# A change to a kernel

A Trainium2 kernel in raw Bass. Each change is traced through the code before it is run; then its result is given, and at the end why.

## The inputs

From the reference program:

~~~python
D_MODEL = 1024
BATCH = 1
SEQ = 256
DEPTH = 2
N_MIXERS = 2
SB_HEADS = 16
SB_HEAD_DIM = D_MODEL // SB_HEADS
Q_BLOCK = 128
D_RNN = (D_MODEL * 5) // 4
LRU_BLOCKS = 10
LRU_BLOCK_W = D_RNN // LRU_BLOCKS
CONV_W = 4
LRU_C = 8.0
D_FF = ((8 * D_MODEL // 3 + 127) // 128) * 128
N_SUB = 3
MACARON_W = 0.5
EPS = 1e-6
N_SB_LAYERS = (DEPTH + 1) // 2
N_LRU_LAYERS = DEPTH // 2
DEPTH_2 = 4
CHUNK = 64
N_MIXERS_2 = 3
MLA_HEADS = 16
QK_NOPE = 64
QK_ROPE = 32
V_HEAD = 64
Q_LORA = 384
KV_LORA = 256
ROPE_THETA = 10000.0
CONV_WIDTH = 31
POOL_WINDOWS = (2, 4, 8, 16)
POOL_GROUPS = len(POOL_WINDOWS)
D_FF_2 = 4 * D_MODEL
NORM_EPS = 1e-6
NEG_INF = -1e30
_first_inputs = second_inputs
_narrow_inputs = second_inputs
_drawn_inputs = setup_inputs
def setup_inputs(seed=0):
    out = dict(first_inputs(seed))
    for name, value in second_inputs(seed + 1).items():
        if name != "x":
            out[name + "_2"] = value
    return out
def setup_inputs(seed=0):
    import zlib
    import numpy as np
    out = dict(_drawn_inputs(seed))
    spreads = {}
    factors = {'lru_b_r': 4.537}
    for name, (base, spread) in spreads.items():
        noise = np.random.default_rng([zlib.crc32(name.encode()), seed]).standard_normal(out[name].shape)
        drawn = base * np.exp(spread * noise) if base else spread * noise
        out[name] = __import__('jax').numpy.asarray(drawn.astype(out[name].dtype))
    for name, factor in factors.items():
        out[name] = (out[name] * factor).astype(out[name].dtype)
    return out
~~~

## The kernel

This version passes the check below. Parts that the changes do not touch are left out, as marked.

~~~python
from contextlib import ExitStack
import numpy as np
import concourse.bass as bass
from concourse import mybir
F32 = mybir.dt.float32
F32R = mybir.dt.float32r
I32 = mybir.dt.int32
ALU = mybir.AluOpType
ACT = mybir.ActivationFunctionType
AX_X = mybir.AxisListType.X
P = 128
D = 1024
S = 256
KD = D // P
F1 = 2816
F2 = 4096
DR = 1280
NB = DR // P
HEADS, DH = 16, 64
NOPE, ROPE, VH = 64, 32, 64
QL, KVL = 384, 256
# ... lines 22 to 28 left out
MODC = 3 * D
KINDS = ["ffn1", "sb", "ffn1", "ffn1", "lru", "ffn1", "mla", "ffn2", "conv", "ffn2", "pool", "ffn2", "mla", "ffn2"]
# ... lines 31 to 34 left out
MODW = MODC // 2
ARENA = 2 * F2 // P * S
FIRSTS = 7
UNITS = KD * MODC // MODW
# ... lines 39 to 44 left out
class Counts:
# ... lines 46 to 49 left out
    def add(self, what, by):
        self.n[what] = self.get(what) + by
# ... lines 52 to 63 left out
def build(nc, t, out, stop=None):
    ctx = ExitStack()
    def sb(name, shape, dt=F32):
        return ctx.enter_context(nc.sbuf_tensor(name, shape, dt))
    def sem(name):
        return ctx.enter_context(nc.semaphore(name))
    with ctx:
# ... lines 71 to 74 left out
        mod_acc = sb("mod_acc", [P, MODC])
# ... lines 76 to 82 left out
        one1 = sb("one1", [P, P])
        tri = sb("tri", [P, P])
        mone = sb("mone", [P, P])
# ... lines 86 to 92 stand in the diff
        share = sb("share", [P, len(WINDOWS), PADP])
# ... lines 94 to 98 left out
        mv = sb("mv", [P, 14, 24])
# ... lines 100 to 105 stand in the diff
               ("mla_kv_norm_g_2", 4), ("conv_b_pw1_2", 16), ("conv_w_dw_2", 8 * WIDTH), ("conv_b_dw_2", 8),
# ... lines 107 to 169 left out
            v[n] for n in ("qf", "kf", "mvt", "cn", "cn_hi", "cn_lo", "unseen", "unseen_r"))
# ... lines 171 to 176 stand in the diff
        def feature(j):
# ... lines 178 to 181 left out
        bk = ctx.enter_context(nc.psum_tensor("bk", [P, 8, 512], F32))
# ... lines 183 to 189 left out
        mod_used = sem("mod_used")
# ... lines 191 to 196 stand in the diff
        rms_ready = sem("rms_ready")
# ... lines 198 to 286 left out
        kinds = KINDS
# ... lines 288 to 298 stand in the diff
            stages = stages[:stop]
        LAST_GROUP = max([0] + [h for z in stages for h in z["groups"]])
        st_pool = [z for z in stages if z["kind"] == "pool"]
        NPIECE = 2 * (stages[-1]["c"] + CHUNKS[stages[-1]["kind"]])
        act_base = [KD * (z["n"] + sum(y["kind"] == "conv" for y in stages[:z["n"]])) for z in stages]
        POST = ("mla", "ffn2", "conv", "pool")
        def after(n):
            return "first" if n == 0 else "final" if n == 6 else "post" if kinds[n - 1] in POST else "plain"
# ... lines 307 to 311 left out
        for st in stages:
# ... lines 313 to 316 left out
        def split(p):
# ... lines 318 to 329 left out
            if c < 2:
                n, wide, at, cw = 2, KVL + ROPE, h * 2 * (KVL + ROPE), KVL + 2 * ROPE
                e = KVL
            else:
                n, wide, at, cw = (2 - h) * 4, NOPE + ROPE, h * 8 * (NOPE + ROPE), P
# ... lines 335 to 338 left out
            return [(lambda o: o3(o)[:, :, 0:wide], lambda r: r3(r)),
                    (lambda o: o3(o)[:, :, wide:wide + f], lambda r: r3(r)[:, :, e + f:e + ROPE]),
                    (lambda o: o3(o)[:, :, wide + f:wide + ROPE], lambda r: r3(r)[:, :, e:e + f])]
        def sq_pair(q):
            return (sig, ev)[q // 2][:, q % 2, :, :]
# ... lines 344 to 350 stand in the diff
            return tmp[:, n, :] if n < KD else sig[:, 0, n - KD, :]
        def mod_of(g):
            return (t["mod_w"][g // 3], g % 3 * MODC) if g < 6 else (t["ada_w_2"][(g - 6) // 2], (g - 6) % 2 * MODC)
        def mod_bias(g):
            return col("mod_b", 24 * g, 24) if g < 6 else col("ada_b_2", 24 * (g - 6), 24)
        def is_free(eng, w, i=0):
            eng.wait_ge(bank_free[w % 2], w // 2 + 1 + i)
# ... lines 358 to 361 left out
        def job_banks(w, n=4, width=S):
            return bk[:, 4 * (w % 2):4 * (w % 2) + n, 0:width]
# ... lines 364 to 371 left out
        def _(sp):
# ... lines 373 to 393 left out
            for u in range(UNITS):
                if u >= FIRSTS:
                    sp.wait_ge(mod_used, 2 + u - FIRSTS + 1)
# ... lines 397 to 464 left out
        def _(pool):
            k = Counts()
            def mod_half(g, r, h):
                w, at = mod_of(g)
                pool.wait_ge(mod_used, UNITS * g + 2 * r + h + 1)
                pool.dma_start(mod_raw[:, h, :].unsqueeze(1),
                               w.rearrange("(k p) m -> p k m", p=P)[:, bass.ds(r, 1),
                                   at + h * MODW:at + (h + 1) * MODW]).then_inc(mod_landed[h], 16)
            def mod_load(g, r):
                for h in range(2):
                    mod_half(g, r, h)
            def mod_unit(g, u):
                if u < UNITS:
                    mod_half(g, u // 2, u % 2)
                elif g < LAST_GROUP:
                    mod_half(g + 1, 0, u - UNITS)
            def mod_next(g, r):
                if r < KD:
# ... lines 483 to 498 stand in the diff
                                   hid_hi[:, tiles(pair, width), :].bitcast(F32), ALU.subtract).then_inc(hid_ready, 1)
            def gate_row(g):
                pool.wait_ge(mod_ready, g + 1)
# ... lines 502 to 507 left out
            pool.memset(ident[:, :], 0.0).then_inc(pool_step, 1)
# ... lines 509 to 531 left out
            for st in stages:
# ... lines 533 to 535 left out
                if st["kind"] == "ffn2":
                    g, n = st["groups"], st["hid"]
# ... lines 538 to 554 stand in the diff
                    pool.memset(unseen[:, 0:64], 1.0)
                    pool.memset(unseen[:, P + 64:2 * P], HIDE)
                    pool.memset(unseen[:, P + 320:P + 384], HIDE).then_inc(late_made, 1)
# ... lines 558 to 566 stand in the diff
                        for tap in range(WIDTH):
# ... lines 568 to 573 stand in the diff
                elif st["kind"] == "pool":
                    for buf in (ph, pa, pb):
# ... lines 576 to 581 left out
                    for q in range(4):
                        pool.wait_ge(pp_ready, q + 1)
                        pool.tensor_tensor(a_lo[:, 2 * q:2 * q + 2, :], pp[:, 2 * q:2 * q + 2, :],
# ... lines 585 to 602 stand in the diff
                    own_keys = sb_m[:, :].rearrange("p (b q) -> p b q", q=P)[:, 0:3:2, :]
                    pool.affine_select(out=own_keys, in_=own_keys, compare_op=ALU.is_gt, fill=HIDE, base=0,
# ... lines 605 to 615 stand in the diff
                            .then_inc(ix_ready, 1)
                    for n in range(NB):
# ... lines 618 to 623 left out
        def _(act):
# ... lines 625 to 645 left out
            def partly(i, o, bias=None):
                act.wait_ge(ss_ready, k.get("ss"))
                act.wait_ge(pre_ready, k.get("pre"))
                act.activation(st_[:, o:o + 1], st_[:, i:i + 1], ACT.Identity, scale=1.0 / D,
                               bias=eps_col[:, 0:1] if bias is None else st_[:, bias:bias + 1]).then_inc(pre_ready, 1)
                k.add("pre", 1)
            def tokens_inverse(i, o, bias=None):
# ... lines 653 to 655 left out
                act.activation(st_[:, 16 + n % 4:17 + n % 4], st_[:, i:i + 1], ACT.Ln, scale=1.0 / D,
                               bias=eps_col[:, 0:1] if bias is None else st_[:, bias:bias + 1]).then_inc(logs_ready, 1)
                act.wait_ge(logs_ready, n + 1)
                act.activation(st_[:, o:o + 1], st_[:, 16 + n % 4:17 + n % 4], ACT.Exp, scale=-0.5).then_inc(inv_ready, 1)
# ... lines 660 to 681 left out
                        tokens_inverse(3, 21, 10)
# ... lines 683 to 691 stand in the diff
                w = stages[g]["w"]
                made = 4 * sum(kd != "pool" for kd in kinds[:g])
                for j in range(KD):
# ... lines 695 to 699 left out
                    if kind == "pool":
                        act.wait_ge(xt_ready, KD * g + j // 2 * 2 + 2)
                        act.activation(ph[:, j, PADP:], turned_x(w, j), ACT.Identity, bias=shift, scale=gain).then_inc(h_ready, 1)
                    elif j % 4 < 2:
                        act.wait_ge(xt_ready, KD * g + j // 2 * 2 + 2)
                        act.activation(a_hi[:, j, :], turned_x(w, j), ACT.Identity, bias=shift, scale=gain).then_inc(ahi_ready, 1)
                        act.activation(feature(j), turned_x(w, j), ACT.Identity, bias=shift, scale=gain).then_inc(f_act, 1)
# ... lines 707 to 740 left out
            def heads_out(n, bank=4):
                if n >= 0 and n % 2 == 0 and n // 2 < HEADS // 2:
                    act.wait_ge(o_done, k.next("o") + 1)
                    act.activation(a_hi[:, n // 2, :], bk[:, bank + n // 2 % 2, 0:S], ACT.Copy).then_inc(ohi_ready, 1)
# ... lines 745 to 748 left out
            act.activation(lsp[:, 0, :], col("lru_lambda", 0, NB), ACT.Abs).then_inc(cact_ready, 1)
            act.wait_ge(cact_ready, 1)
            act.activation(lsp[:, 1, :], lsp[:, 0, :], ACT.Exp, scale=-1.0).then_inc(cact_ready, 1)
            pieces(0, 2)
            for st in stages:
# ... lines 754 to 768 left out
                act.wait_ge(mod_ready, g + 1)
# ... lines 770 to 792 left out
                elif st["kind"] == "mla":
# ... lines 794 to 835 left out
                    scale = (NOPE + ROPE) ** -0.5
# ... lines 837 to 839 left out
                    for m in range(HEADS // 2 + 4):
                        if m < HEADS // 2:
# ... lines 842 to 844 left out
                            for n in (2 * m, 2 * m + 1):
                                for a in range(2):
                                    s = slice(P * a, P + 2 * P * a)
                                    ins = act.activation(two(mp, m)[:, n % 2, s], bk[:, 2 * (m % 2) + n % 2, s], ACT.Exp,
                                                         bias=low[:, n, a:a + 1], scale=scale,
# ... lines 850 to 863 left out
                elif st["kind"] == "conv":
                    for b in range(4):
                        pieces(p + 4 + 4 * b, p + 8 + 4 * b)
                        is_done(act, c + 1 + 2 * b)
                        for e in range(2):
                            ins = act.activation(sig[:, b % 2, e, :], job_banks(w + b)[:, e, :], ACT.Sigmoid,
                                                 bias=col("conv_b_pw1_2", KD + 2 * b + e))
                        ins.then_inc(csig_ready, 1)
                    def diagonals(n):
                        if n - CONV_DVE >= DIAGS:
                            act.wait_ge(dw_done, n - CONV_DVE - DIAGS + 1)
                        for tap in range(WIDTH):
                            ins = act.activation(diag[:, (n - CONV_DVE) % DIAGS, tap, :], ident[:, :], ACT.Copy,
                                                 scale=col("conv_w_dw_2", KD * tap + n))
                        ins.then_inc(diag_act, 1)
                    def filtered(n):
                        act.wait_ge(dw_done, n - CONV_DVE + 1)
                        act.activation(cacc[:, n, :], job_banks(w + 4)[:, n - CONV_DVE, :], ACT.Identity,
                                       bias=col("conv_b_dw_2", n)).then_inc(conv_act, 1)
# ... lines 883 to 932 left out
                elif st["kind"] == "sb":
                    for b in range(4):
                        pieces(p + 4 + 4 * b, p + 8 + 4 * b)
                        is_done(act, c + 2 + 2 * b)
                        act.activation(qk[:, 4 * b:4 * b + 4, :], job_banks(w + b), ACT.Copy,
                                       scale=DH ** -0.5 if b < 2 else 1.0).then_inc(bank_free[(w + b) % 2], 1)
# ... lines 939 to 948 left out
                    for m in range(HEADS // 2 + 3):
                        if m < HEADS // 2:
# ... lines 951 to 957 left out
                            act.activation(two(sb_l, m), two(sb_l, m), ACT.Ln, bias=1.0).then_inc(l_ready, 1)
                        if 1 <= m <= HEADS // 2:
# ... lines 960 to 962 left out
                            act.activation(two(sb_w, m - 1), z_banks(m - 1), ACT.Exp).then_inc(e_ready, 1)
# ... lines 964 to 968 left out
                elif st["kind"] == "lru":
                    for b in range(5):
# ... lines 971 to 982 left out
                        for n in range(max(first - NB, 0), first + 4 - NB):
# ... lines 984 to 986 left out
                            act.activation(lxc[:, n, :], lxb[:, n, 0:S], ACT.Identity,
                                           bias=col("lru_conv_b", n), scale=col("lru_conv_w", n)).then_inc(xc_first, 1)
# ... lines 989 to 1006 left out
        def _(pe):
            k = Counts()
            pe.sem_inc(piece_used, OPS)
            def piece(p, i, ready, xs, kt, outs, first, last):
                pe.wait_ge(lo_ready, 2 * RAWS + p + 1 + 8 * i)
                n = 2
                for r in range(n):
                    if ready is not None:
                        pe.wait_ge(*ready(kt + r))
# ... lines 1016 to 1034 left out
            def by_token(w):
                def go(wh, wl, xh, xl, first, last):
                    for b in range(2):
                        o = job_banks(w, 2, 512)[:, b, :]
                        s = slice(P * b, P * b + P)
                        pe.matmul(o, xh[:, s], wh, start=first, stop=False)
                        pe.matmul(o, xh[:, s], wl, start=False, stop=False)
# ... lines 1042 to 1052 stand in the diff
                pe.wait_ge(lo_ready, 2 * RAWS + p + 1)
                for b, a, e in CUTS[2:]:
# ... lines 1055 to 1065 left out
            def keep_busy(bank, n):
                for _ in range(n):
                    pe.matmul(bank[:, 0:P], one1[:, :], one1[:, :], start=True, stop=True)
# ... lines 1069 to 1109 left out
            def gate_up(c, w, i, second=None, act_from=None):
                is_free(pe, w, i)
                for q in range(4):
                    p = 2 * c + q
                    pe.wait_ge(lo_ready, 2 * RAWS + p + 1 + 8 * i)
                    for r in range(4):
                        f = q % 2 * 4 + r
                        if act_from is not None and q == 0 and f == 0:
                            first_feature([(job_banks(w)[:, m, :], *(z[:, p % OPS, P * m:P * m + P] for z in (w_hi, w_lo)))
                                           for m in range(2)], act_from)
                            continue
                        if act_from is not None and q < 2:
                            pe.wait_ge(act_ready, act_from + f + 1)
                        for m in range(2):
                            o = job_banks(w)[:, q // 2 * 2 + m, :]
                            wh, wl = (z[:, p % OPS, 256 * r + P * m:256 * r + P * m + P] for z in (w_hi, w_lo))
                            pe.matmul(o, wh, a_hi[:, f, :], start=(f == 0), stop=False)
                            pe.matmul(o, wh, a_lo[:, f, :], start=False, stop=False)
                            ins = pe.matmul(o, wl, a_hi[:, f, :], start=False, stop=(f == KD - 1))
                    ins.then_inc(piece_used, 1)
                    if second is not None and q == 1:
                        second()
# ... lines 1132 to 1143 left out
            def head_out(h, v, wt, ready, bank=4):
                m, r = h // 2, slice(DH * (h % 2), DH * (h % 2) + DH)
                pe.wait_ge(*ready)
# ... lines 1147 to 1153 left out
                if h == HEADS - 1:
                    k.add("oact", HEADS // 2)
            def turn(w, blocks):
                is_free(pe, w)
                for j, b in enumerate(blocks):
                    r = b.shape[0]
# ... lines 1160 to 1175 stand in the diff
            pe.wait_ge(loaded, 16 * NLOADS)
            turn(0, [rows[0:min(P, NROW - P * j), j, :] for j in range(NPT)])
            turned()
# ... lines 1179 to 1182 left out
            pe.matmul(bk[:, 2, 0:S], one1[0:1, :], pos_f[:, :], start=True, stop=True).then_inc(rope_in, 1)
            mod_sum(0, 0)
            turned()
            pe.wait_ge(rope_read, 1)
            for st in stages:
# ... lines 1188 to 1198 stand in the diff
                act_in = lambda f: (act_ready, nq + f + 1)
                first_in = lambda f: act_in(f) if f else (ahi_ready, KD * k.get("ahi") + 1)
                if st["kind"] == "ffn2":
                    first_gate_up(c, w, nq, early(g))
                    turned()
                    gate_up(c + 2, w + 1, 0)
                    with pe.Fori(1, 4) as i:
# ... lines 1206 to 1212 stand in the diff
                    def by_columns(w, starts):
                        def go(p, r, f, xs, first, last):
                            wh, wl = (z[:, p % OPS, :] for z in (w_hi, w_lo))
                            xh, xl = (z(f) for z in xs)
# ... lines 1217 to 1292 left out
                    for m in range(HEADS // 2 + 3):
# ... lines 1294 to 1304 left out
                        if 2 <= m < HEADS // 2 + 2:
# ... lines 1306 to 1309 left out
                            for e in range(2):
                                for a in range(3):
                                    ins = pe.transpose(bk[:, 4 + e, P * a:P * a + P],
                                                       two(mp, h)[:, e, P * a:P * a + P], ident[:, :])
                            ins.then_inc(pt_done, 1)
                        if m >= 3:
                            h = m - 3
                            for e in range(2):
# ... lines 1318 to 1324 stand in the diff
                    gate_up(c + 2, w + 1, 0)
                    with pe.Fori(1, 2) as i:
                        for b in range(2):
                            gate_up(c + 2 * b, w + b, i)
# ... lines 1329 to 1341 left out
                    for n in range(CONV_DVE, KD):
# ... lines 1343 to 1350 left out
                        for tap in range(WIDTH):
                            ins = pe.matmul(job_banks(w + 4)[:, n - CONV_DVE, :], diag[:, (n - CONV_DVE) % DIAGS, tap, :],
                                            cu[:, n, tap:tap + S], start=(tap == 0), stop=(tap == WIDTH - 1))
                        ins.then_inc(dw_done, 1)
# ... lines 1355 to 1361 stand in the diff
                        if q % 2 == 0:
                            is_free(pe, w + q // 2)
# ... lines 1364 to 1375 left out
                elif st["kind"] == "ffn1":
                    first_gate_up(c, w, nq, early(g))
                    turned()
                    gate_up(c + 2, w + 1, 0)
                    with pe.Fori(1, 4) as i:
# ... lines 1381 to 1390 stand in the diff
                            job(c + 2 * b, w + b, i, A, 0, KD, first_in if i + b == 0 else None,
                                by_feature(w, nq) if i + b == 0 else None)
                            turned()
# ... lines 1394 to 1398 left out
                    for m in range(HEADS // 2 + 2):
# ... lines 1400 to 1419 left out
                        if m >= 2:
                            for e in range(2):
# ... lines 1422 to 1428 stand in the diff
                        turned()
# ... lines 1430 to 1432 left out
                    for n in range(NB):
# ... lines 1434 to 1436 left out
                        pe.matmul(bk[:, n % 8, 0:S], lw[:, n, :], lxc[:, n, :], start=True, stop=True)
                        pe.matmul(bk[:, n % 8, S:2 * S], lw[:, NB + n, :], lxc[:, n, :], start=True, stop=True)\
# ... lines 1439 to 1445 stand in the diff
            dve.sem_inc(lo_ready, 2 * RAWS)
            dve.sem_inc(mod_used, 2)
# ... lines 1448 to 1463 left out
            def mod_add(g, r, h):
# ... lines 1465 to 1469 left out
                else:
                    src = mod_raw[:, h, :]
                    dve.wait_ge(mod_landed[h], 16 * (UNITS // 2 * (g - 1) + r + 1))
# ... lines 1473 to 1478 stand in the diff
                                         in1=a, op0=ALU.mult, op1=ALU.add).then_inc(mod_used, 1)
            def turn_in(dst, w, n):
                dve.wait_ge(turn_done, k.next("turn") + 1)
                dve.tensor_copy(dst, job_flat(w, n)).then_inc(turn_read, 1)
            def mod_finish(g, w):
                dve.wait_ge(turn_done, k.next("turn") + 1)
                dve.tensor_tensor(mv[:, g, :], mod_out(w), mod_bias(g), ALU.add).then_inc(turn_read, 1)
                dve.wait_ge(turn_read, k.get("turn"))
                gain = col("norm_g", 8 * g, 8) if g < 6 else col("norm_g_2", 16 * (g - 6), 8)
                dve.scalar_tensor_tensor(out=mv_a[:, g, :], in0=mv[:, g, 8:16], scalar=1.0, in1=gain,
                                         op0=ALU.add, op1=ALU.mult)
                gate = mv[:, g, 16:24]
                if g >= 6:
                    ins = dve.tensor_tensor(mv_g[:, g, :], gate, col("norm_g_2", 16 * (g - 6) + 8, 8), ALU.mult)
                elif g % 3 == 1:
                    ins = dve.tensor_scalar(mv_g[:, g, :], gate, 1.0, None, ALU.add)
                else:
                    ins = dve.tensor_scalar(mv_g[:, g, :], gate, 1.0, 0.5, ALU.add, ALU.mult)
                ins.then_inc(mod_ready, 1)
            def inverse():
                s = k.get("rms") % 2
                dve.wait_ge(rms_ready, k.next("rms") + 1)
                return inv[:, s, :]
            def final_norm():
                dve.wait_ge(row_in, 16)
                for b in range(2):
                    dve.wait_ge(inv_ready, k.next("inv") + 1)
# ... lines 1506 to 1509 left out
            def tokens_normed(g):
                o = 20 if after(g) == "plain" else 22
                for b in range(2):
                    dve.wait_ge(inv_ready, k.next("inv") + 1)
                    for a, e in ((0, 512), (512, 1024)) if b == 0 else ((0, 256), (256, 512), (512, 1024)):
                        dve.tensor_scalar(xt[:, b, a:e], x[:, b, a:e], st_[:, o + b:o + b + 1], None, ALU.mult)\
                            .then_inc(xn_ready, 1)
# ... lines 1517 to 1524 stand in the diff
                    if j < KD and j % 4 >= 2 and kind != "pool":
                        dve.wait_ge(xt_ready, KD * g + j // 2 * 2 + 2)
                        dve.tensor_scalar(feature(j), turned_x(w, j), mv_a[:, g, j:j + 1], mv[:, g, j:j + 1],
                                          ALU.mult, ALU.add).then_inc(f_dve, 1)
# ... lines 1529 to 1541 left out
            def gated(g, w, i):
                b, a, e = CUTS[i]
                y = y_bank(w, b, a, e)
                if kinds[g] == "conv":
                    u = conv_y[:, b, a:e]
                    dve.tensor_tensor(u, y, conv_bias[:, a:e], ALU.add).then_inc(u_ready, 1)
                    dve.wait_ge(u_ready, k.next("u") + 1)
                    y = u
                if kinds[g] == "pool":
                    u = pool_y[:, b, a:e]
                    own_wait(own(dve.tensor_tensor(u, y, pool_bias[:, a:e], ALU.add)))
# ... lines 1553 to 1558 left out
            def added(g, i):
                b, a, e = CUTS[i]
                dve.wait_ge(t_ready, 4 * g + i + 1)
                dve.tensor_tensor(x[:, b, a:e], x[:, b, a:e], xt[:, b, a:e], ALU.add).then_inc(x_ready, 1)
            def first_half(g, w, c):
# ... lines 1564 to 1567 left out
                if kinds[g] not in POST:
# ... lines 1569 to 1574 stand in the diff
                    else:
                        is_done(dve, c)
                    gated(g, w, i)
                    if kinds[g] not in POST:
                        added(g, i)
            def post(g):
                for b in range(2):
                    dve.wait_ge(inv_ready, k.next("inv") + 1)
                    dve.wait_ge(t_ready, 4 * g + 4)
                    for h in range(2):
                        s = slice(512 * h, 512 * h + 512)
                        dve.scalar_tensor_tensor(out=x[:, b, s], in0=xt[:, b, s], scalar=st_[:, 20 + b:21 + b],
                                                 in1=x[:, b, s], op0=ALU.mult, op1=ALU.add).then_inc(x_ready, 1)
# ... lines 1588 to 1602 left out
            own_wait(own(dve.tensor_scalar(r, u, 2.0, None, ALU.add)))
# ... lines 1604 to 1606 left out
            own_wait(own(dve.tensor_scalar(s, r2, 1.0 / 17, 1.0 / 15, ALU.mult, ALU.add)))
            for d in (13, 11, 9, 7, 5, 3, 1):
                own_wait(own(dve.tensor_tensor(s, s, r2, ALU.mult)))
                own_wait(own(dve.tensor_scalar(s, s, 1.0 / d, None, ALU.add)))
            own_wait(own(dve.scalar_tensor_tensor(out=s, in0=s, scalar=2.0, in1=r, op0=ALU.mult, op1=ALU.mult)))
            own_wait(own(dve.tensor_scalar(r, col("lru_lambda", 0, NB), -1.0, 0.0, ALU.mult, ALU.max)))
            own_wait(own(dve.tensor_tensor(s, s, r, ALU.add)))
# ... lines 1614 to 1616 left out
            own_wait(own(dve.tensor_copy(rcol[:, :], bk[:, 0, 0:2])))
            ang, tr, red = rs[:, 0, :], rs[:, 1, :], rs[:, 2, :]
            dve.tensor_scalar(ang, bk[:, 2, 0:S], rcol[:, 0:1], None, ALU.mult).then_inc(rope_read, 1)
# ... lines 1620 to 1635 left out
            for st in stages:
# ... lines 1637 to 1833 left out
                elif st["kind"] == "ffn1":
# ... lines 1835 to 1841 left out
                    def two_jobs(i):
                        for b in range(2):
                            for h in range(2):
                                pieces(p + 4 + 4 * b + 2 * h, p + 6 + 4 * b + 2 * h, i)
                                mod_add(st["groups"][0], 2 * i + b, h)
                            product(w + b, c + 2 + 2 * b, b, n + 2 * i + b, i)
                    two_jobs(0)
                    with dve.Fori(1, 4) as i:
# ... lines 1850 to 1860 stand in the diff
                        for u in range(6 - m):
                            pieces(p + 48 + 12 * m + 2 * u, p + 50 + 12 * m + 2 * u)
                            if u < 6 - 2 * m:
                                v = 5 + 7 * m + u + (m == 0 and u > 2)
# ... lines 1865 to 1870 stand in the diff
                            first_half(g, w + 11, c + 28)
                elif st["kind"] == "sb":
# ... lines 1873 to 1876 left out
                    for m in range(HEADS // 2 + 3):
                        heads_out(2 * (m - 3), 6)
                        if m < HEADS // 2:
# ... lines 1880 to 1882 left out
                            dve.scalar_tensor_tensor(out=two(sb_s, m), in0=z_banks(m), scalar=0.0, in1=two(sb_l, m),
                                                     op0=ALU.max, op1=ALU.add).then_inc(sp_ready, 1)
# ... lines 1885 to 1891 left out
                elif st["kind"] == "lru":
# ... lines 1893 to 1911 left out
                    for n in range(NB):
                        own_wait(step[n])
                        dve.scalar_tensor_tensor(out=lri[:, n, 0, :], in0=lri[:, n, 0, :], scalar=1.0,
                                                 in1=lru_t(n), op0=ALU.add, op1=ALU.mult).then_inc(v_ready, 1)
# ... lines 1916 to 1952 left out
~~~

## The check

Each version is built for the chip and then run in the instruction-level simulator with its race detector on. The run must end, and the outputs must be finite and agree with the reference within bounds. A version can fail by a data race, a semaphore race, a deadlock, NaN or inf, wrong values, a read of memory that it has not written, or a refusal by the build. The simulator fills memory that was never written with NaN and refuses most reads of bytes that still belong to an earlier tile. The race detector takes semaphore waits and drains, with what follows from them, as order. Queue order serves between TensorE's matmuls and transposes, except in the row-tile case below; on another engine it does not order a compute instruction's write after an earlier compute instruction's read, whatever the distance. It also counts as data races, when nothing orders them, two engines on one PSUM bank and 32-partition quadrant, reads included; two matmuls from different row tiles of one tiling mode into one bank and quadrant; and two Pool instructions in which different Q7 cores both read or both write the same 16 partitions, the cores being counted from each operand's start partition. A wait on an engine's compute instruction covers its earlier compute instructions. Most reads of SBUF or PSUM bytes last written under another tensor's name are refused, padding included.

## Change 1, to the kernel above

~~~diff
--- before.py
+++ after.py
@@ -86,7 +86,7 @@
         ident = sb("ident", [P, P])
         eps_col = sb("eps_col", [P, 1])
         lsp = sb("lsp", [P, 6, NB])
-        rms = sb("rms", [P, 2, S])
+        rms = sb("rms", [P, 1, S])
         inv = sb("inv", [P, 2, S])
         rope = sb("rope", [P, S])
         rcol = sb("rcol", [P, 2])
@@ -100,6 +100,7 @@
         mv_a = sb("mv_a", [P, 14, KD])
         st_ = sb("st", [P, 32])
         mv_g = sb("mv_g", [P, 14, KD])
+        mod_row = sb("mod_row", [MODC // P, P])
         vec = [("mod_b", 2 * 72), ("norm_g", 48), ("c", 8),
                ("lru_conv_w", 40), ("lru_conv_b", 10), ("lru_b_r", 10), ("lru_b_i", 10), ("lru_lambda", 10),
                ("c_2", 8), ("ada_b_2", 4 * 48), ("norm_g_2", 4 * 4 * 8), ("mla_q_norm_g_2", 6),
@@ -171,6 +172,7 @@
         mp = place([("under_mp", [P, 2 * HEADS * S + 2 * D], F32), ("mp", [P, 6, 384], F32)])["mp"]
         mpt = tmp[:, 0:6, :].rearrange("p k s -> p (k s)").rearrange("p (n q) -> p n q", q=384)
         gate_rows = nc.dram_tensor("gate_rows", (len(KINDS), D), F32).ap()
+        folds = nc.dram_tensor("folds", (2, P, MODC), F32).ap()
         xt = tmp[:, :, :].rearrange("p (b k) s -> p b (k s)", b=2)
         gate = sig[:, :, :, :].rearrange("p a b s -> p (a b s)")
         spare = ev[:, :, :, :].rearrange("p a b s -> p (a b s)")
@@ -191,6 +193,7 @@
         turn_done = sem("turn_done")
         turn_read = sem("turn_read")
         mod_ready = sem("mod_ready")
+        fold_done = sem("fold_done")
         sq_ready = sem("sq_ready")
         log_ready = sem("log_ready")
         mean_done = sem("mean_done")
@@ -288,11 +291,14 @@
         CHUNKS = {"ffn1": 34, "sb": 16, "lru": 16, "mla": 14, "ffn2": 32, "conv": 12, "pool": 1}
         WJOBS = {"ffn1": 13, "sb": 8, "lru": 7, "mla": 12, "ffn2": 10, "conv": 7, "pool": 2}
         PAIRS = {"ffn1": 11, "ffn2": 16}
+        STEPS = 9
         GROUPS = {"ffn1": 2, "sb": 1, "mla": 1, "ffn2": 1}
         stages, c, w, hid, grp = [], 0, 0, 0, 1
         for n, kind in enumerate(kinds):
             groups = list(range(grp, min(grp + GROUPS.get(kind, 0), len(kinds))))
             late = stages[-1]["groups"][-1] if n and stages[-1]["groups"] else None
+            if "pool" in kinds[n - 1:n + 1] and n:
+                late = stages[9]["groups"][-1] if kind != "pool" else None
             stages.append(dict(kind=kind, n=n, c=c, w=w, hid=hid, groups=groups, late=late, nth=kinds[:n].count(kind)))
             c, w, hid, grp = c + CHUNKS[kind], w + WJOBS[kind], hid + PAIRS.get(kind, 0), grp + len(groups)
         if stop is not None:
@@ -344,7 +350,7 @@
         def sq_of(j):
             return sq_pair(j // 2)[:, j % 2, :]
         def mod_out(w):
-            return bk[:, 4 * (w % 2) + 1, S:S + MODC // P]
+            return bk[:, 4 * (w % 2) + 3, S:S + MODC // P]
         MEAN_CONV = 2 * sum(z["kind"] == "mla" for z in stages[:8]) + 1
         X_END = 4 * len(kinds) + 4
         def lru_t(n):
@@ -483,16 +489,25 @@
                     mod_load(g, r)
                 elif g < LAST_GROUP:
                     mod_load(g + 1, 0)
-            def mod_rest(g, beside=None):
-                with pool.Fori(0, 3) as i:
-                    for b in range(2):
-                        mod_load(g, 2 * i + b + 1)
-                        if beside is not None:
-                            beside(i, b)
-                for b in range(2):
-                    mod_next(g, 7 + b)
-                    if beside is not None:
-                        beside(3, b)
+            def fold(g, i):
+                if g is None:
+                    return
+                if i == 0:
+                    pool.wait_ge(mod_used, 2 + UNITS * (g + 1))
+                    if g > 1:
+                        pool.wait_ge(fold_done, 16 * STEPS * (g - 1))
+                    pool.dma_start(folds[g % 2], mod_acc[:, :]).then_inc(fold_done, 16)
+                    return
+                pool.wait_ge(fold_done, 16 * (STEPS * (g - 1) + i))
+                if i == STEPS - 1:
+                    pool.wait_ge(mod_ready, g)
+                    pool.dma_start(mod_row[:, :], folds[g % 2, 0].rearrange("(j p) -> j p", p=P)).then_inc(fold_done, 16)
+                    return
+                n = P >> i
+                wide = min(MODW, n * MODC // 16)
+                flat = folds[g % 2].rearrange("k f -> (k f)")
+                upper, lower = (flat[a * MODC:(a + n) * MODC].rearrange("(q f) -> q f", f=wide) for a in (0, n))
+                pool.dma_start(upper, lower, accum_op=ALU.add, max_dma_last_dim=4 * MODW).then_inc(fold_done, 16)
             def hid_low(n, pair, slot, width=2):
                 pool.wait_ge(hhi_ready, n + 1)
                 pool.tensor_tensor(hid_lo[:, tiles(pair, width), :], ev[:, slot, :, :],
@@ -538,17 +553,19 @@
                     def two_low(i, b):
                         for e in range(2):
                             hid_low(n + 4 * i + 2 * b + e, 4 * i + 2 * b + e, e)
-                    with pool.Fori(0, 4) as i:
+                    for i in range(4):
                         for b in range(2):
                             two_low(i, b)
                             if g and b == 1:
                                 mod_load(g[0], i + 1)
+                            fold(st["late"], 2 * i + b + 1)
                     gate_tile(st["n"])
                     if g:
                         for r in range(5, KD):
                             mod_next(g[0], r)
                     if g:
                         mod_next(g[0], KD)
+                        fold(g[0], 0)
                 elif st["kind"] == "mla":
                     pool.memset(unseen[:, :], 0.0).then_inc(pool_step, 1)
                     pool.wait_ge(pool_step, k.next("pstep") + 3)
@@ -558,9 +575,12 @@
                     for r in range(1, KD + 1):
                         if st["groups"]:
                             mod_next(st["groups"][0], r)
+                        fold(st["late"], r)
                         if r == 5:
                             is_done(pool, st["c"] + 10)
                             gate_tile(st["n"])
+                    if st["groups"]:
+                        fold(st["groups"][0], 0)
                 elif st["kind"] == "conv":
                     pool.memset(cu[:, :, 0:WIDTH - 1], 0.0).then_inc(cu_zero, 1)
                     for n in range(CONV_DVE, CONV_ACT):
@@ -568,6 +588,8 @@
                             ins = pool.tensor_scalar(diag[:, (n - CONV_DVE) % DIAGS, tap, :], ident[:, :],
                                                      col("conv_w_dw_2", KD * tap + n), None, ALU.mult)
                         ins.then_inc(diag_ready, 1)
+                    for i in range(1, STEPS):
+                        fold(st["late"], i)
                     pool.wait_ge(ln_ready, 1)
                     gate_tile(st["n"])
                     pool.dma_start(conv_bias[:, :], whole_row(t["conv_b_pw2_2"])).then_inc(row_in, 16)
@@ -585,18 +607,28 @@
                                            a_hi[:, 2 * q:2 * q + 2, :].bitcast(F32), ALU.subtract).then_inc(act_ready, 2)
                 elif st["kind"] == "ffn1":
                     g, n = st["groups"][0], st["hid"]
-                    mod_rest(g, lambda i, b: hid_low(n + 2 * i + b, 2 * i + b, b))
+                    for j in range(KD):
+                        mod_next(g, j + 1)
+                        hid_low(n + j, j, j % 2)
+                        fold(st["late"], j + 1)
+                    fold(g, 0)
                     for b in range(3):
                         if b:
                             mod_next(g + 1, b)
                         hid_low(n + 8 + b, 8 + b, b % 2)
+                        fold(g, b + 1)
                     gate_tile(st["n"])
                     if st["n"] == 5:
                         pool.wait_ge(hid_ready, 2 + n + 11)
                         pool.dma_start(spare, whole_row(t["final_norm_g"])).then_inc(row_in, 16)
-                    for r in range(3, KD):
+                    for i in (4, 5, 6):
+                        fold(g, i)
+                    mod_next(g + 1, 3)
+                    for i in (7, 8):
+                        fold(g, i)
+                    for r in range(4, KD + 1):
                         mod_next(g + 1, r)
-                    mod_next(g + 1, KD)
+                    fold(g + 1, 0)
                 elif st["kind"] == "sb":
                     pool.memset(sb_m[:, :], 0.0).then_inc(pool_step, 1)
                     pool.wait_ge(pool_step, 3 + k.next("pstep"))
@@ -605,11 +637,15 @@
                                        pattern=[[0, 2], [1, P]], channel_multiplier=-1).then_inc(later_made, 1)
                     for r in range(1, KD + 1):
                         mod_next(st["groups"][0], r)
+                        fold(st["late"], r)
                         if r == 2:
                             is_done(pool, st["c"] + 2)
                             gate_tile(st["n"])
+                    fold(st["groups"][0], 0)
                 elif st["kind"] == "lru":
                     pool.memset(lxb[:, :, 0:TAPS - 1], 0.0).then_inc(xb_zero, 1)
+                    for i in range(1, STEPS):
+                        fold(st["late"], i)
                     for n in range(NB):
                         pool.wait_ge(ri_ready, n + 1)
                         pool.tensor_tensor(lri[:, n, 1, :], lri[:, n, 1, :], lxc[:, n, :], ALU.mult)\
@@ -683,9 +719,9 @@
             def inverse_root(bank, scale):
                 act.wait_ge(mean_done, k.next("mean") + 1)
                 n = k.next("root")
-                act.activation(rms[:, n % 2, :], bank, ACT.Ln, bias=eps_col[:, 0:1], scale=scale).then_inc(log_ready, 1)
+                act.activation(rms[:, 0, :], bank, ACT.Ln, bias=eps_col[:, 0:1], scale=scale).then_inc(log_ready, 1)
                 act.wait_ge(log_ready, n + 1)
-                act.activation(inv[:, n % 2, :], rms[:, n % 2, :], ACT.Exp, scale=-0.5).then_inc(rms_ready, 1)
+                act.activation(inv[:, n % 2, :], rms[:, 0, :], ACT.Exp, scale=-0.5).then_inc(rms_ready, 1)
             def root(w, scale=1.0):
                 inverse_root(job_flat(w, S), scale)
             def a_high(g, kind, p):
@@ -1042,11 +1078,13 @@
                         ins = pe.matmul(o, xl[:, s], wh, start=False, stop=last)
                     return ins
                 return go
-            def job(c, w, i, xs, kt0, kts, ready, outs=None, tail=None):
+            def job(c, w, i, xs, kt0, kts, ready, outs=None, tail=None, beside=None):
                 is_free(pe, w, i)
                 n = (kts + 1) // 2
                 for q in range(n if tail is None else n - 1):
                     piece(2 * c + q, i, ready, xs, kt0 + 2 * q, outs or by_feature(w), q == 0, q == n - 1)
+                    if beside is not None and q == n // 2:
+                        mod_sum(beside, w - 1)
                 if tail is not None:
                     last_piece(2 * c + n - 1, w, xs, kt0 + 2 * n - 2)
             def last_piece(p, w, xs, kt):
@@ -1160,16 +1198,18 @@
                     ins = pe.transpose(job_flat(w, 2048)[:, P * j:P * j + r], b, ident[0:r, 0:r])
                 ins.then_inc(turn_done, 1)
                 k.add("turn", 1)
-            def mod_sum(g, w, a=0, b=MODC // P):
-                if a == 0:
-                    is_free(pe, w)
-                    pe.wait_ge(mod_used, 2 + UNITS * (g + 1))
-                for j in range(a, b):
-                    ins = pe.matmul(mod_out(w)[:, j:j + 1], mod_acc[:, P * j:P * j + P], one1[:, 0:1],
-                                    start=True, stop=True)
-                if b == MODC // P:
-                    ins.then_inc(turn_done, 1)
-                    k.add("turn", 1)
+            def mod_sum(g, w):
+                is_free(pe, w)
+                if g == 0:
+                    pe.wait_ge(mod_used, 2 + UNITS)
+                    for j in range(MODC // P):
+                        ins = pe.matmul(mod_out(w)[:, j:j + 1], mod_acc[:, P * j:P * j + P], one1[:, 0:1],
+                                        start=True, stop=True)
+                else:
+                    pe.wait_ge(fold_done, 16 * STEPS * g)
+                    ins = pe.transpose(mod_out(w), mod_row[:, :], ident[0:MODC // P, 0:MODC // P])
+                ins.then_inc(turn_done, 1)
+                k.add("turn", 1)
             def turned():
                 pe.wait_ge(turn_read, k.get("turn"))
             pe.wait_ge(consts, 1)
@@ -1188,11 +1228,10 @@
                 c, w, g = st["c"], st["w"], st["n"]
                 A = (y_hi, y_lo)
                 H = (lambda f: hid_hi[:, f, :], lambda f: hid_lo[:, f, :])
-                if st["late"]:
-                    mod_sum(st["late"], w)
-                elif g:
+                if g:
+                    turned()
                     is_free(pe, w)
-                    keep_busy(job_banks(w)[:, 3, :], 16 if after(g) == "post" else 6)
+                    keep_busy(job_banks(w)[:, 3, :], 16 if after(g) == "post" else 8)
                 turn_x(w)
                 turned()
                 nq = act_base[g]
@@ -1206,7 +1245,7 @@
                         for b in range(2):
                             gate_up(c + 2 * b, w + b, i)
                     job(c + 16, w + 8, 0, H, 0, F2 // P, lambda f: (hid_ready, 2 + st["hid"] + f // 2 + 1), by_token(w + 8))
-                    job(c + 24, w + 9, 0, H, 0, F2 // P, None, by_token(w + 9), tail=True)
+                    job(c + 24, w + 9, 0, H, 0, F2 // P, None, by_token(w + 9), tail=True, beside=st["late"])
                 elif st["kind"] == "mla":
                     C = (lambda f: cn_hi[:, f, :], lambda f: cn_lo[:, f, :])
                     nc_ = 3 * st["nth"]
@@ -1318,7 +1357,7 @@
                                 head_out(2 * h + e, mvt, mpt[:, 2 * (h % 2) + e, :], (pt_ready, m0 + h + 1), 6)
                     pe.wait_ge(oact_ready, k.get("oact"))
                     job(c + 10, w + 10, 0, A, 0, KD, None, by_token(w + 10))
-                    job(c + 12, w + 11, 0, A, 0, KD, None, by_token(w + 11), tail=True)
+                    job(c + 12, w + 11, 0, A, 0, KD, None, by_token(w + 11), tail=True, beside=st["late"])
                 elif st["kind"] == "conv":
                     first_gate_up(c, w, nq, early(g))
                     turned()
@@ -1355,7 +1394,7 @@
                     part_mean((2, 3, 6, 7))
                     y_mean(w + 6)
                     job(c + 8, w + 5, 0, A, 0, KD, lambda f: (act_ready, nq + KD + f + 1), by_token(w + 5))
-                    job(c + 10, w + 6, 0, A, 0, KD, None, by_token(w + 6), tail=True)
+                    job(c + 10, w + 6, 0, A, 0, KD, None, by_token(w + 6), tail=True, beside=st["late"])
                 elif st["kind"] == "pool":
                     pe.wait_ge(lo_ready, 2 * RAWS + 2 * c + 2)
                     for q in range(4):
@@ -1381,10 +1420,10 @@
                         for b in range(2):
                             gate_up(c + 2 * b, w + b, i)
                     for b in range(8, 11):
-                        gate_up(c + 2 * b, w + b, 0, second=(lambda: mod_sum(st["groups"][0], w + 9)) if b == 8 else None)
+                        gate_up(c + 2 * b, w + b, 0, second=(lambda: mod_sum(st["late"], w + 10)) if b == 9 and st["late"] else None)
                         turned()
                     job(c + 22, w + 11, 0, H, 0, 22, lambda f: (hid_ready, 2 + st["hid"] + f // 2 + 1), by_token(w + 11))
-                    job(c + 28, w + 12, 0, H, 0, 22, None, by_token(w + 12), tail=True)
+                    job(c + 28, w + 12, 0, H, 0, 22, None, by_token(w + 12), tail=True, beside=st["groups"][0])
                 elif st["kind"] == "sb":
                     for i in range(2):
                         for b in range(2):
@@ -1422,7 +1461,7 @@
                                 head_out(2 * (m - 2) + e, vt, two(sb_w, m - 2)[:, e, :], (e_ready, m - 1), 6)
                     pe.wait_ge(oact_ready, HEADS // 2)
                     job(c + 12, w + 6, 0, A, 0, KD, None, by_token(w + 6))
-                    job(c + 14, w + 7, 0, A, 0, KD, None, by_token(w + 7), tail=True)
+                    job(c + 14, w + 7, 0, A, 0, KD, None, by_token(w + 7), tail=True, beside=st["late"])
                 elif st["kind"] == "lru":
                     for b in range(5):
                         job(c + 2 * b, w + b, 0, A, 0, KD, first_in if b == 0 else None, by_feature(w, nq) if b == 0 else None)
@@ -1439,7 +1478,7 @@
                             .then_inc(ri_done, 1)
                     pe.wait_ge(ri_ready, NB)
                     job(c + 10, w + 5, 0, A, 0, NB, lambda f: (lact_ready, f + 1), by_token(w + 5))
-                    job(c + 13, w + 6, 0, A, 0, NB, None, by_token(w + 6), tail=True)
+                    job(c + 13, w + 6, 0, A, 0, NB, None, by_token(w + 6), tail=True, beside=st["late"])
         @block.vector
         def _(dve):
             k = Counts()
@@ -1473,6 +1512,8 @@
                 dve.wait_ge(mod_used, UNITS * g + 2 * r + h + 1)
                 a = mod_acc[:, h * MODW:(h + 1) * MODW]
                 if isinstance(r, int) and r == 0:
+                    if g >= 2:
+                        dve.wait_ge(fold_done, 16 * (STEPS * (g - 2) + 1))
                     dve.tensor_scalar(a, src, cc[:, 0:1], None, ALU.mult).then_inc(mod_used, 1)
                     return
                 dve.scalar_tensor_tensor(out=a, in0=src, scalar=cc[:, bass.ds(r, 1)],
@@ -1517,8 +1558,6 @@
             def a_values(g, kind, p):
                 w = stages[g]["w"]
                 tokens_normed(g)
-                if stages[g]["late"]:
-                    mod_finish(stages[g]["late"], w)
                 dve.wait_ge(mod_ready, g + 1)
                 made = 4 * sum(kd != "pool" for kd in kinds[:g])
                 for j in range(KD + 1):
@@ -1569,6 +1608,8 @@
                     for i in range(2):
                         added(g, i)
             def second_half(g, w, c):
+                if stages[g]["late"] and kinds[g] != "ffn1":
+                    mod_finish(stages[g]["late"], w - 1)
                 for i in (2, 3):
                     if i == 2:
                         dve.wait_ge(tail_done, tail_base[g] + 1)
@@ -1850,11 +1891,11 @@
                         two_jobs(i)
                     for b in range(8, 11):
                         pieces(p + 4 * b + 4, p + 4 * b + 6)
-                        if b == 8:
-                            mod_finish(st["groups"][0], w + 9)
-                        else:
+                        if b > 8:
                             mod_add(st["groups"][1], b - 9, 1)
                         pieces(p + 4 * b + 6, p + 4 * b + 8)
+                        if b == 9 and st["late"]:
+                            mod_finish(st["late"], w + 10)
                         mod_add(st["groups"][1], b - 8, 0)
                         product(w + b, c + 2 * b + 2, b % 2, n + b)
                     for m in range(2):
@@ -1865,6 +1906,8 @@
                                 mod_add(st["groups"][1], v // 2, v % 2)
                             if m == 0 and u == 2:
                                 mod_add(st["groups"][1], 4, 0)
+                        if m:
+                            mod_finish(st["groups"][0], w + 11)
                         if m:
                             second_half(g, w + 12, c + 34)
                         else:
~~~

### Trace

1. Hunks in order. `rms` goes from two slots to one. `mod_row` [24,128] is added in SBUF. `folds` (2,128,3072) is added in DRAM, and `fold_done` is a new semaphore. `STEPS = 9`; `late` is changed around the pool stage. `mod_out` moves from bank 1 to bank 3 of its group. `mod_rest` is removed and `fold` added. Pool code in ffn2, mla, conv, ffn1, sb and lru gets fold calls. `inverse_root` uses `rms[:, 0, :]` only. `job` gets `beside`. `mod_sum` becomes a transpose of `mod_row` for g > 0. Stage starts gain `turned()`. Tail jobs pass `beside`. DVE `mod_add` waits on `fold_done` at r = 0, and `mod_finish` moves from `a_values` into `second_half` and the ffn1 code.

2. Space. `rms` gives back 256*4 = 1024 bytes per partition and `mod_row` takes 128*4 = 512, so SBUF shrinks by 512 bytes. `folds` is in DRAM.

3. Group table. Stage 0 has groups [1,2]. Then: 1 sb [3] late 2; 2 [4,5] late 3; 3 [6,7] late 5; 4 lru late 7; 5 [8,9] late None; 6 mla [10] late 9; 7 [11] late 10; 8 conv late 11; 9 [12] None. Stage 10, pool, has `kinds[9:11]` containing pool and gets None. Stage 11 gets 12 from `stages[9]`, with groups [13]. Stage 12 has late 13, stage 13 None. Is every group finished before its stage? Group 1 ends in stage 0, 2 in stage 1, 3 and 4 in stage 2, 5 and 6 in 3, 7 in 4, 8 in 5, 9 in 6, 10 in 7, 11 in 8, 12 in 11, 13 in 12. Stage n needs group n, so each is early enough; 12 and 13 end exactly one stage ahead.

4. Fold arithmetic. Step 0 copies 128 rows. Step 1 has n = 64 and `wide` = min(1536, 12288) = 1536, adding rows 64..127 to 0..63. Step 4 has n = 8, wide 1536. Step 7 has n = 1, wide 192, adding row 1 to row 0. Step 8 loads row 0 as [24,128]. Source and destination never overlap. The accumulate is issued from Pool; the Trainium skill's DMA page ties accumulation to SWDGE, so the engine is legal.

5. Are the accumulates ordered? The same page warns that accumulates touching bytes of another DMA need a semaphore wait. Step i waits `16 * (STEPS * (g - 1) + i)`, which is every earlier fold DMA: for g = 1, i = 1 that is 16; for g = 13, i = 8 it is 16*116 = 1856. Step 0 waits 144*(g-1) for g > 1. At most one fold DMA is in flight, so no threshold can be filled by a later DMA either.

6. `mod_acc` reuse. `mod_add(g, 0, h)` waits 16*(9(g-2)+1), which is the copy of group g-1. For g = 2 that is 16, for g = 13 it is 16*100. The copy itself waits `2 + UNITS * (g + 1)`, all 16 units of group g. Group 1 overwrites what PE read for group 0, ordered through `mod_finish(0)` by `turn_done`. No race here.

7. `mod_row` reuse. Step 8 waits `mod_ready >= g`, which is `mod_finish(g-1)`, itself after PE's transpose of g-1. PE waits 144*g, which includes step 8. The transpose takes [24,128] with `ident[0:24, 0:24]` and gives [128,24], element (p,j) being column 128j+p, as the old matmul gave.

8. Deadlock in ffn1, stage 2 (g = 4, late 3). Pool's j = 0..7 does loads r = 1..7, then group 5 r = 0, `hid_low`, and fold(3,1..8). fold(3,8) needs `mod_ready` 3, reached in stage 1. fold(4,0) needs group 4's last unit, which DVE adds in trip i = 3. DVE at b = 8 waits for fold(4,0), which depends on product 7 and nothing later. PE in b = 9 waits for 144*3, already issued before fold(4,0). DVE has done the pieces of PE's b = 9 job at b = 8, before `mod_finish(3)`, so PE gets its operands.

9. Does the later half wedge? Pool's `mod_next(g+1, 3)` needs six units of g+1 used. DVE adds units 0..4 over b = 8..10 and unit 5 at m = 0, u = 0. Unit 8, r = 4, is added at m = 0, u = 2, and Pool loads it after fold(4,8). That fold needs `mod_ready` 4, given at b = 9. Units 12..15 come at m = 1, then `mod_finish(4)`. PE's last job calls `mod_sum` at q = 5, after pieces that DVE prepares ahead. No cycle.

10. Other stages. `beside` fires at q = n // 2: with n = 4 at q = 2 of 0..2; n = 5 at 2 of 0..3; n = 16 at 8; n = 11 at 5. All are reached in tail jobs. ffn2's eight calls give steps 1..8; mla and sb give r = 1..8; conv and lru use `range(1, STEPS)`. Stage 12 folds 13, whose copy was issued at the end of stage 11. DVE's finish in `second_half` stands before `tail_done`, and the wait needs fewer PE pieces than `tail_done` did. Lines 533 to 535 of the Pool loop are left out, so any use of `late` there cannot be judged.

11. PSUM. In a tail job w, `mod_out(w-1)` is bank 3 of the other group, columns 256..279. The by-token output there is `job_banks(w, 2, 512)`, banks 0 and 1, which DVE may be reading; bank 3 differs, so no conflict. In ffn1 b = 9, `is_free(pe, w + 10)` guards the bank, and `turned()` follows before `gate_up(w + 10)` writes it. At the next stage the new `turned()` stands before `keep_busy` and `turn_x`. Turn counts run in one order on both engines: late, then groups[0].

12. `rms` in one slot. Ln of root n+1 writes the bytes that Exp of root n read, both on ACT, where queue order does not cover the write. Before, the wait `log_ready` for root n+1 covered Exp n before Ln n+2. Now another wait has to cover it, such as the one on `mean_done` of n+1. If ACT makes squares for the second mean after Exp n, or DVE does after `inverse()`, PE's wait on them covers Exp n. The mla call sites (794 to 835) and the mean's waits are left out. The printed lines show neither a race nor its closing.

13. `folds` is fully written by step 0 before any read, both halves of `mod_acc` included. `hid_low` with Python integers replaces the loop and keeps the pairs 0..15.

14. Forecast. The fold chain, group order, bank move and turn order all close. The riskiest new access is the `rms[:, 0, :]` write after Exp. Among the new accesses that are fully shown it is the `mod_row` DMA, closed by `pool.wait_ge(mod_ready, g)`. A pass is the likelier outcome, with a data race on `rms` the main alternative.

Verdict before the run: it passes the check (chance of passing: 69 in 100).

### Result

The version passed the check. It also gave the right result on a Trainium2 chip.

## Why change 1 passed

A near version failed with a data race:

~~~text
PsumBankConflict: PSUM bank conflict (core 0): DVE READ(bk) and the earlier PE WRITE(bk) both use PSUM bank 7, partitions 0-31, and nothing orders them: the earlier instruction is PE instruction #1378 and engine DVE is only synchronized with PE instructions through #1360.
Prior Instruction I-6906 :  PE Matmult out=[dt.float32@bk_set+3584:[[4096, 128], [1, 128]]] in=[dt.float32@one1_set:[[128, 128], [1, 128]], dt.float32@one1_set:[[128, 128], [1, 128]]] start_tensor_calc=True stop_tensor_calc=True tile_size=(128, 128) tile_position=(0, 0) 
[cut]
~~~

From that version to this one:

~~~diff
--- before.py
+++ after.py
@@ -495,4 +495,6 @@
                 if i == 0:
                     pool.wait_ge(mod_used, 2 + UNITS * (g + 1))
+                    if g > 1:
+                        pool.wait_ge(fold_done, 16 * STEPS * (g - 1))
                     pool.dma_start(folds[g % 2], mod_acc[:, :]).then_inc(fold_done, 16)
                     return
@@ -1228,4 +1230,5 @@
                 H = (lambda f: hid_hi[:, f, :], lambda f: hid_lo[:, f, :])
                 if g:
+                    turned()
                     is_free(pe, w)
                     keep_busy(job_banks(w)[:, 3, :], 16 if after(g) == "post" else 8)
~~~

The place most easily broken is the moved `mod_out`, now bank `4 * (w % 2) + 3`. The tail job of a stage runs `mod_sum(beside, w - 1)`. If the next stage starts at w, that result sits under w - 2, the same parity, in the very bank that `keep_busy(job_banks(w)[:, 3, :], ...)` writes. DVE reads it in `mod_finish`. `is_free(pe, w)` waits on `bank_free`, which ACT raises here behind DVE's `first_half` only, and `mod_finish` comes after that, so `is_free` does not order that read. The line that does is `turned()`, which waits for `turn_read` to reach every turn counted so far.

The near version lacked it. Its message names PE #1378, a matmul with `one1` as both operands at `bk_set+3584`: 3584 / 512 = 7, so bank 7, columns 0 to 127, the shape of `keep_busy`. The DVE read is likely the one in `mod_finish`; the message does not name its line. DVE was synchronised with PE only through #1360. Different columns do not help: the message and the Trainium skill's PSUM page both count bank and 32-partition quadrant.

The other differing line, the `fold_done` wait before step 0, makes earlier folds land first. No run of a version lacking only that wait is shown.

The trace in hindsight. The forecast was right. Step 11 decided it: "the new `turned()` stands before `keep_busy` and `turn_x`". It did not say that `mod_out` of the previous tail job and `keep_busy` share bank 3 of one group, nor that `is_free` misses that read, so the main risk was closed only in passing. Step 5 named the other added wait with its right value, 144*(g-1). Step 12 rested on left-out lines; the pass settles its `rms` doubt for the checker, and the separate chip run gave the right result. Step 10 left open the unseen lines at the head of the Pool loop, which the pass also settles for the checker.

To carry over. When a small PSUM result moves to another bank and is read later, list every following write to that bank, filler matmuls included. Check that a wait or an explicit drain before each covers the result's reader, such as a wait on its increment or on a later compute instruction of its engine, and not just the bank's other users.
